# A change to a kernel

A Trainium2 kernel in raw Bass. Each change is traced through the code before it is run; then its result is given, and at the end why.

## The inputs

From the reference program:

~~~python
D_MODEL = 1024
BATCH = 1
SEQ = 512
DEPTH = 2
DEC_BATCH = 8
DEC_SEQ = 16
PAST_LEN = 1024
CHUNK = 64
HEAD_DIM = 64
H_RET = 6
H_SWA = 6
KV_SWA = 2
G_SWA = H_SWA // KV_SWA
H_CA = 4
MIX_WIDTH = (H_RET + H_SWA + H_CA) * HEAD_DIM
SWA_WINDOW = 128
SWA_PREV_CHUNKS = SWA_WINDOW // CHUNK
SWA_ROWS = SWA_PREV_CHUNKS * CHUNK
CA_PREV_CHUNKS = 8
CA_ROWS = CA_PREV_CHUNKS * CHUNK
REL_CLIP = 128
N_REL = 2 * REL_CLIP + 1
D_FF = 2816
CONV_W = 3
EPS = 1e-6
ROPE_BASE = 10000.0
NEG_INF = -1e30
SPLIT_HEADS = (H_RET, H_RET, H_RET, H_RET, H_SWA, KV_SWA, KV_SWA, H_CA, H_CA, H_CA)
SPLIT_SIZES = tuple(h * HEAD_DIM for h in SPLIT_HEADS)
IN_COLS = sum(SPLIT_SIZES)
kernel_name = "hybrid_streaming_encoder_step"
_drawn_inputs = setup_inputs
def setup_inputs(seed: int = 0) -> dict:
    key = jax.random.key(seed)
    ks = jax.random.split(key, 24)
    f32 = jnp.float32
    def nrm(k, shape, scale):
        return jax.random.normal(k, shape, f32) * scale
    swa_rows = min(SWA_ROWS, PAST_LEN)
    ca_rows = min(CA_ROWS, PAST_LEN)
    return {
        "x_prompt": nrm(ks[0], (BATCH, SEQ, D_MODEL), 1.0),
        "x_sample": nrm(ks[1], (DEC_BATCH, DEC_SEQ, D_MODEL), 1.0),
        "cache_swa_k": nrm(ks[2], (DEPTH, DEC_BATCH, swa_rows, KV_SWA, HEAD_DIM), 1.0),
        "cache_swa_v": nrm(ks[3], (DEPTH, DEC_BATCH, swa_rows, KV_SWA, HEAD_DIM), 1.0),
        "cache_ca_k": nrm(ks[4], (DEPTH, DEC_BATCH, ca_rows, H_CA, HEAD_DIM), 1.0),
        "cache_ca_v": nrm(ks[5], (DEPTH, DEC_BATCH, ca_rows, H_CA, HEAD_DIM), 1.0),
        "state_ret": nrm(ks[6], (DEPTH, DEC_BATCH, H_RET, HEAD_DIM, HEAD_DIM), 1.0),
        "state_ffn_conv": nrm(ks[7], (DEPTH, DEC_BATCH, CONV_W - 1, D_FF), 1.0),
        "w_in": nrm(ks[8], (DEPTH, D_MODEL, IN_COLS), D_MODEL ** -0.5),
        "w_out": nrm(ks[9], (DEPTH, MIX_WIDTH, D_MODEL), MIX_WIDTH ** -0.5),
        "attn_sinks": nrm(ks[10], (DEPTH, H_SWA), 0.5),
        "rel_bias_table": nrm(ks[11], (DEPTH, N_REL, H_CA), 0.1),
        "norm_mix": 1.0 + nrm(ks[12], (DEPTH, D_MODEL), 0.01),
        "norm_ffn": 1.0 + nrm(ks[13], (DEPTH, D_MODEL), 0.01),
        "w_gate": nrm(ks[14], (DEPTH, D_MODEL, D_FF), D_MODEL ** -0.5),
        "w_up": nrm(ks[15], (DEPTH, D_MODEL, D_FF), D_MODEL ** -0.5),
        "conv_w": nrm(ks[16], (DEPTH, CONV_W, D_FF), CONV_W ** -0.5),
        "conv_b": nrm(ks[17], (DEPTH, D_FF), 0.01),
        "w_down": nrm(ks[18], (DEPTH, D_FF, D_MODEL), D_FF ** -0.5),
        "norm_final": 1.0 + nrm(ks[19], (D_MODEL,), 0.01),
    }
def setup_inputs(seed=0):
    import zlib
    import numpy as np
    out = dict(_drawn_inputs(seed))
    spreads = {}
    factors = {'attn_sinks': 64.0,
     'rel_bias_table': 4.815,
     'norm_mix': 3.362,
     'norm_ffn': 4.892,
     'conv_b': 7.32,
     'norm_final': 32.353}
    for name, (base, spread) in spreads.items():
        noise = np.random.default_rng([zlib.crc32(name.encode()), seed]).standard_normal(out[name].shape)
        drawn = base * np.exp(spread * noise) if base else spread * noise
        out[name] = jnp.asarray(drawn.astype(out[name].dtype))
    for name, factor in factors.items():
        out[name] = (out[name] * factor).astype(out[name].dtype)
    return out
~~~

## The kernel

This version passes the check below. Parts that the changes do not touch are left out, as marked.

~~~python
import concourse.bass as bass
from concourse import mybir
from contextlib import ExitStack
F32 = mybir.dt.float32
F32R = mybir.dt.float32r
ALU = mybir.AluOpType
ACT = mybir.ActivationFunctionType
AX = mybir.AxisListType
DEPTH, D_MODEL, D_FF, HEAD_DIM = 2, 1024, 2816, 64
SEQ, STREAMS, STEP = 512, 8, 16
P = 128
PROMPT_BLOCKS = SEQ // P
# ... lines 13 to 102 left out
    def wait(self, engine, layer, key):
        engine.wait_ge(self.sem, layer * len(self.keys) + self.place[key])
def build(nc, x_in, consts, w_in, w_out, w_gu, w_down, gains, gain_final, conv_par, sinks, sinks_rows, rel, rel_rows,
# ... lines 106 to 108 left out
    with ctx:
# ... lines 110 to 187 left out
        TAB = sb("TAB", [P, H_CA, CA_CACHE])
        MS = sb("MS", [P, 5, P])
        CO = sb("CO", [P, 4, P])
        with ExitStack() as under:
            QC = sb("QC", [P, STREAMS, 2, 2 * STEP], scope=under)
            ZC = sb("ZC", [P, 4, P], scope=under)
            QS = sb("QS", [P, STREAMS, SWA_ROWS], scope=under)
            PROBS = sb("PROBS", [P, 2, CA_CACHE + STEP], scope=under)
            TURNED = sb("TURNED", [P, 2, 640], scope=under)
        QKT = sb("QKT", [P, 6, FRAMES])
        PSUM = ctx.enter_context(nc.psum_tensor("PSUM", [P, 8, 512], F32))
        def const(name):
            return CONST[:, _C[name][0]:_C[name][1]]
        IDENT, ONES = const("ident"), const("ones")
        WINDOW = const("window")
        raw_loaded = [sem(f"raw_loaded{s}") for s in range(2)]
        hi_ready = [sem(f"hi_ready{s}") for s in range(2)]
        lo_ready = [sem(f"lo_ready{s}") for s in range(2)]
        unit_used = [sem(f"unit_used{s}") for s in range(2)]
        const_loaded, once_loaded, gain_loaded = sem("const_loaded"), sem("once_loaded"), sem("gain_loaded")
        SP_X, ACT_X = (4, 5, 6, 7), (1, 2, 3)
        x_loaded = [sem(f"x_loaded{k}") for k in range(KT)]
        sinks_loaded = sem("sinks_loaded")
        ONCE = 16 * 2
        turned_loaded = sem("turned_loaded")
        states_loaded, rel_loaded, rel_rows_loaded = sem("states_loaded"), sem("rel_loaded"), sem("rel_rows_loaded")
        swa_loaded, swa_values_loaded = sem("swa_loaded"), sem("swa_values_loaded")
        cak_loaded = [sem(f"cak_loaded{s}") for s in range(2)]
        cav_loaded = [sem(f"cav_loaded{s}") for s in range(2)]
        hist_loaded = sem("hist_loaded")
        copied, attention_stored, tails_stored, y_stored = (sem("copied"), sem("attention_stored"),
                                                            sem("tails_stored"), sem("y_stored"))
        STORES = 4
        state_stored = sem("state_stored")
        NORMS = ("mix", "ffn")
        squares_step = signal("squares_step", [(n, k) for n in NORMS for k in range(2 * KT - 1)])
        column_sums = signal("column_sums", NORMS)
        head_raw, head_hi, head_lo = sem("head_raw"), sem("head_hi"), sem("head_lo")
        head_frames_hi, head_frames_lo = sem("head_frames_hi"), sem("head_frames_lo")
        HEAD_FRAMES, HEAD_WIDTH = slice(0, HALF_PROMPT), GROUP_WIDTH[0]
        head_zeros, head_square, head_added = sem("head_zeros"), sem("head_square"), sem("head_added")
        root_ready = signal("root_ready", NORMS)
        rstd_ready = signal("rstd_ready", ("mix columns", "mix", "ffn"))
        normed_hi = signal("normed_hi", [(n, k) for n in NORMS for k in range(KT)])
        normed_lo = signal("normed_lo", [(n, k) for n in NORMS for k in range(KT)])
        residual = sem("residual")
        RESIDUALS = KT * (1 + FFN_HALVES)
        grouped = signal("grouped", [(g, b) for g in range(GROUPS) for b in range(SAMPLE)])
        token_ready = signal("token_ready", [(g, b) for g in range(GROUPS) for b in range(BLOCKS)])
        in_copied = signal("in_copied", range(FEATURES))
        turned = signal("turned", range(BLOCKS))
        qk_ready = signal("qk_ready", range(BLOCKS))
        rotary_step = signal("rotary_step", [(b, s) for b in range(BLOCKS) for s in range(5)])
        zeroed = signal("zeroed", ["retention", "queries", "swa queries", "new rows"])
        jobs, taker = [], {}
        def job(key, engine):
            jobs.append(key)
            taker[key] = engine
        def score_jobs(unit):
            kind, i = unit
            if kind == "swa":
                return [("swa scores", i, kv, g) for g in (0, 2) for kv in range(KV_SWA)]
            if kind == "ca":
                return [("ca scores", i, h) for h in range(H_CA if i else 2)]
            if kind == "swa sample":
                return [("swas scores", a) for a in range(3)]
            return [("cas scores", i, a) for a in range(2)]
        def turn_jobs(unit):
            kind, i = unit
            if kind == "swa":
                return [("swa turn", i, g) for g in range(G_SWA)]
            if kind == "ca":
                return [("ca turn", i, h) for h in range(H_CA if i else 1)]
            if kind == "swa sample":
                return [("swas turn", a) for a in range(4)]
            return [("cas turn", i, a) for a in range(2)]
        def out_jobs(unit):
            kind, i = unit
            if kind == "swa sample":
                return [("swas out", a) for a in range(2)]
# ... lines 268 to 275 stand in the diff
        for u in ATT_UNITS[:2]:
            for k in score_jobs(u):
                job(k, "dve")
        for n in range(-1, len(ATT_UNITS)):
            for u in ATT_UNITS[n + 1:n + 2]:
                for k in turn_jobs(u):
                    job(k, "act")
            for u in ATT_UNITS[n + 3:n + 4]:
                for k in score_jobs(u):
                    job(k, "act" if u[0] == "swa sample" else "dve")
            for u in ATT_UNITS[n + 1:n + 2]:
                for k in repeat_jobs(u):
                    job(k, "act")
            if n == len(ATT_UNITS) - 1:
                for b in range(BLOCKS):
                    job(("mix", b), "dve")
            for u in ATT_UNITS[max(n, 0):n + 1]:
                for k in out_jobs(u):
                    job(k, "dve")
            if n == CAS_BACK:
                job(("cas back",), "dve")
        MIXED_PARTS = [("swa", 0), ("swa", 1), ("sample", 0), ("ca", 0), ("ca", 1)]
        REPEATED = [u for u in ATT_UNITS if repeat_jobs(u)]
        order = {k: n for n, k in enumerate(jobs)}
        FIRST_BANK = (OUT_BANK - len(jobs)) % 8
        att_done = signal("att_done", jobs)
        out_dve = signal("out_dve", [k for k in jobs if taker[k] == "dve"])
        out_act = signal("out_act", [k for k in jobs if taker[k] == "act"])
        mixed_hi = signal("mixed_hi", list(range(BLOCKS)) + MIXED_PARTS)
        mixed_lo = signal("mixed_lo", MIXED_PARTS)
        RET_STEPS = [[("scores", 0)]]
        for b in range(PROMPT_BLOCKS):
            RET_STEPS.append([("state", b), ("out", b), ("scores", b + 1)])
        RET_STEPS += [[("out", SAMPLE), ("sample state", 0)], [("sample state", 1), ("sample state", 2)], []]
        def ret_slots(b):
            return slice(RET_OUT, RET_OUT + 3) if b < SAMPLE else slice(RET_Q, RET_Q + 3)
        RET_JOBS = [k for step in RET_STEPS for k in step]
        RET_BANK = {"scores": 4, "state": 2, "out": 3}
        SAMPLE_STATE_BANK = (2, 6, 7)
        ret_done = signal("ret_done", RET_JOBS)
        ret_dve = signal("ret_dve", [("scores", 0)] + [k for b in range(PROMPT_BLOCKS)
                                                       for k in (("state", b), ("scores", b + 1))]
                         + [("sample state", a) for a in range(3)])
        ret_act = signal("ret_act", [("out", b) for b in range(BLOCKS)])
        def ret_bank(key):
            kind, i = key
            if kind == "scores":
                return PSUM[:, 4:6, 0:384]
            return PSUM[:, SAMPLE_STATE_BANK[i] if kind == "sample state" else RET_BANK[kind], :]
        def taken(key):
            return {"dve": out_dve, "act": out_act}[taker[key]]
        def bank(key, width=512):
            return PSUM[:, (order[key] + FIRST_BANK) % 8, 0:width]
        sinks_negated = sem("sinks_negated")
        def score_parts(u):
            return 2 if u[0] == "swa" or u[0] == "ca" and u[1] else 1
        row_max = signal("row_max", [(u, part) for u in ATT_UNITS if u[0] != "swa" for part in range(score_parts(u))])
        shift_ready = signal("shift_ready", [(u, part) for u in ATT_UNITS if u[0].startswith("swa")
                                             for part in range(score_parts(u))])
        EXPS = {"swa": H_SWA, "ca": H_CA, "swa sample": 0, "ca sample": 3}
        exp_done = signal("exp_done", [(u, h) for u in ATT_UNITS for h in range(EXPS[u[0]])])
        sink_diff = signal("sink_diff", [u for u in ATT_UNITS if u[0] == "swa"])
        sink_exp = signal("sink_exp", [u for u in ATT_UNITS if u[0].startswith("swa")])
        denominator = signal("denominator", [u for u in ATT_UNITS if u[0] != "ca"])
        inverse = signal("inverse", ATT_UNITS)
        inverted = signal("inverted", REPEATED)
        probs_scaled = signal("probs_scaled", [u for u in ATT_UNITS if u[0] == "swa sample"])
        state_sum = signal("state_sum", list(range(PROMPT_BLOCKS)) + [("s", a) for a in range(3)])
        ret_stat = signal("ret_stat", [(b, s) for b in range(BLOCKS) for s in range(5)]
                          + ["variance", "inverse"])
        ret_scaled, ret_gated = signal("ret_scaled", ["scaled"]), signal("ret_gated", ["gated"])
        ret_root = signal("ret_root", ["root"])
        states_zeroed = signal("states_zeroed", ["states"])
        window_added = signal("window_added", ["window"])
        spread_q = signal("spread_q", ["queries"])
        spread_k = signal("spread_k", range(H_RET))
        queries_spread = signal("queries_spread", ["ca", "swa"])
        pool_passed, sync_passed = sem("pool_passed"), sem("sync_passed")
        pads_zeroed, hist_placed = sem("pads_zeroed"), sem("hist_placed")
        gate_copied = sem("gate_copied")
# ... lines 356 to 377 left out
        def product_wait(engine, l, n, extra=0):
# ... lines 379 to 493 left out
        def mixed_part(x, part):
            kind, pair = part
# ... lines 496 to 500 left out
        def mixed_source(part):
            kind, pair = part
# ... lines 503 to 521 left out
        def _(sp):
# ... lines 523 to 536 left out
            for l in range(DEPTH):
# ... lines 538 to 557 left out
                def load_keys(r):
                    att_done.wait(sp, l, ("cas scores", r - 1, 1))
                    for b2 in range(2):
                        sp.dma_start(CAK[:, b2, :, :], ca_kt[l, 2 * r + b2]).then_inc(cak_loaded[b2], 16)
                def load_values(r):
                    att_done.wait(sp, l, ("cas out", r - 1))
# ... lines 564 to 610 left out
        def _(pool):
# ... lines 612 to 656 left out
            for l in range(DEPTH):
# ... lines 658 to 684 left out
                att_done.wait(pool, l, ("cas out", 3))
# ... lines 686 to 761 left out
        def _(act):
# ... lines 763 to 807 left out
            def exps(l, u):
# ... lines 809 to 819 left out
                elif kind == "ca":
# ... lines 821 to 852 left out
            def take_turns(l, u):
                kind, i = u
                for m, k in enumerate(turn_jobs(u)):
# ... lines 856 to 860 left out
                    elif kind == "ca":
# ... lines 862 to 864 left out
                        src, dst = bank(k, 4 * SWA_ROWS), PTS[:, 4 * SWA_ROWS * m:4 * SWA_ROWS * (m + 1)]
                    else:
                        w = P if m else 512
                        src, dst = bank(k, w), TURNED[:, i % 2, 512 * m:512 * m + w]
                    out_act.done(nc.scalar.activation(dst, src, ACT.Copy), k)
            def take_repeat(l, u):
                for k in repeat_jobs(u):
                    n = G_SWA if u[0] == "swa" else H_CA // 2
                    att_done.wait(act, l, k)
                    out_act.done(nc.scalar.activation(repeated(u)[:, 0:n, :], bank(k, P * n)
                                                      .rearrange("p (s n) -> p s n", s=n), ACT.Copy), k)
            act.dma_start(GAIN[:, :, :, :], gains).then_inc(gain_loaded, 16)
            act.dma_start(X[:, 0, :], x_in[:, 0, :]).then_inc(x_loaded[0], 16)
            for k in ACT_X:
                act.dma_start(X[:, k, :], x_in[:, k, :]).then_inc(x_loaded[k], 16)
            act.wait_ge(head_zeros, 1)
            nc.scalar.activation(MEAN[:, 0:1], MS[:, 0, 0:1], ACT.Copy)
            def head_squares(tiles):
                for k in tiles:
                    act.wait_ge(x_loaded[k], 16)
                    nc.scalar.activation(F[:, k, :], X[:, k, :], ACT.Square).then_inc(head_square, 1)
            act.wait_ge(head_raw, 16)
            nc.scalar.activation(WH[:, 0, 0:HEAD_WIDTH], RAW[:, 0, 0:HEAD_WIDTH], ACT.Copy).then_inc(head_hi, 1)
            act.wait_ge(gain_loaded, 16)
            act.wait_ge(x_loaded[0], 16)
            gain = GAIN[:, 0, 0, 0:1]
            nc.scalar.activation(XNH[:, 0, HEAD_FRAMES], X[:, 0, HEAD_FRAMES], ACT.Copy, scale=gain).then_inc(head_frames_hi, 1)
            normed_hi.done(nc.scalar.activation(XNH[:, 0, HEAD_FRAMES.stop:], X[:, 0, HEAD_FRAMES.stop:], ACT.Copy, scale=gain),
                           ("mix", 0))
            act.wait_ge(raw_loaded[0], 16)
            nc.scalar.activation(WH[:, 0, HEAD_WIDTH:], RAW[:, 0, HEAD_WIDTH:], ACT.Copy).then_inc(hi_ready[0], 1)
            norm_hi(0, "mix", 0, KT, [1])
            hi(0, 1)
            norm_hi(0, "mix", 0, KT, range(2, 4))
            head_squares(range(3))
            norm_hi(0, "mix", 0, KT, range(4, KT))
            act.dma_start(CONST[:, :], consts).then_inc(const_loaded, 16)
            head_squares(range(3, 5))
            act.dma_start(SINK[:, :, :], bass.AP(tensor=sinks.tensor, offset=sinks.offset,
                                                 ap=[[0, P], [1, DEPTH * H_SWA]])).then_inc(sinks_loaded, 16)
            act.dma_start(SINKR[0:SWA_ROWS, :], sinks_rows).then_inc(sinks_loaded, 16)
            act.dma_start(GAINF[:, :], gain_final).then_inc(once_loaded, 16)
            act.dma_start(CONVP[:, :, :, :], conv_par).then_inc(once_loaded, 16)
            for l in range(DEPTH):
                for n in range(2, IN_UNITS):
                    hi(l, n, width=unit_width(n))
                    if l == 0 and n == 2:
                        head_squares(range(5, KT - 1))
                    if n == 4:
                        act.wait_ge(const_loaded, 16)
                        norm(l, "mix")
                        rstd_ready.wait(act, l, "mix columns")
                    for g in range(GROUPS):
                        if n == GROUP_UNIT[g] + KT // SLABS:
                            take_group(l, g)
                    f = n - 2 - FEATURE_UNIT
                    if n == FEATURE_UNIT + 1:
                        take_qk(l, 0)
                    if 1 <= f <= BLOCKS:
                        take_retention(l, f - 1)
                    if 0 <= f < PROMPT_BLOCKS:
                        take_qk(l, f + 1)
                for u in ATT_UNITS[:2]:
                    exps(l, u)
                ret_stat.wait(act, l, "variance")
                ret_root.done(nc.scalar.activation(VAR[:, :, :], VAR[:, :, :], ACT.Sqrt), "root")
                for n, u in enumerate(ATT_UNITS):
                    take_turns(l, u)
                    if n and n + 1 != SWA_SAMPLE:
                        for v in ATT_UNITS[n + 1:n + 2]:
                            exps(l, v)
                    if n + 2 == SWA_SAMPLE:
                        exps(l, ATT_UNITS[n + 2])
                    take_repeat(l, u)
                    if n == OUT_WEIGHTS:
                        for m in range(2):
                            hi(l, OUT_UNIT + m)
                for b in range(BLOCKS):
                    att_done.wait(act, l, ("mix", b))
                    src = bank(("mix", b), 3 * P).rearrange("p (t n) -> p t n", t=3)
# ... lines 945 to 951 stand in the diff
                act.wait_ge(once_loaded, ONCE)
                for m in range(2, KT + 1):
                    hi(l, OUT_UNIT + m)
                    if m > 2:
                        norm_hi(l, "ffn", 1, l * RESIDUALS + 2 * KT, [m - 3])
                product_wait(act, l, OUT_UNIT + KT - 1)
                norm_hi(l, "ffn", 1, l * RESIDUALS + 2 * KT, range(EARLY, KT))
                hi(l, FFN_UNIT + 1)
                norm(l, "ffn")
                def block_round(t, name):
                    if name[0] == "a":
                        act.wait_ge(quarters_loaded[t % 2], quarters_count(l, t))
                    else:
                        act.wait_ge(sum_done, sum_count(l, t, name))
                    g, q, h = run_index(t, name), ring_slot(t, name), t // FF_HALF
                    if g >= RING:
                        act.wait_ge(block_used, block_count(l, t, name) - RING)
                    elif q < RING - 1:
                        n = (DOWN_UNIT, KT - 1) if h else (FFN_UNIT, PLAIN - 1)
                        product_wait(act, l, n[0] + q // 2, n[1])
                    elif h:
                        act.wait_ge(block_used, slot_left(l, 0, (q,)))
                    nc.scalar.activation(block_slot(t, name)[0], block_source(t, name), ACT.Copy).then_inc(block_hi, 1)
                def frame_round(name):
                    step = {"b11": 3, "b12": 3, "b21": KT - 1, "b22": KT - 1}.get(name, name)
                    act.wait_ge(frame_step, frame_count(l, step, FRAME_STEPS))
                    if name[0] == "t":
                        product_wait(act, l, FFN_UNIT + 1, PLAIN - 1)
                    out = B12H[:, :, :] if name == "b12" else frame_part(name)[0]
                    nc.scalar.activation(out, frame_source(name), ACT.Copy).then_inc(frame_hi, 1)
                def tap(t):
                    n = l * FF_TILES + t
                    act.wait_ge(hist_placed, n + 1)
                    act.wait_ge(product_done, CREDIT + 2 * n)
                    act.wait_ge(gate_copied, CREDIT + 2 * n + 2)
                    nc.scalar.activation(CT[:, :], GP[:, 2:], ACT.Copy, scale=conv_par_of(l, t)(2)).then_inc(tap_done, 1)
                def gelu(t):
                    act.wait_ge(conv_step, CREDIT + 2 * (l * FF_TILES + t) + 2)
                    nc.scalar.activation(CT[:, :], CT[:, :], ACT.Gelu_apprx_tanh, bias=conv_par_of(l, t)(3))\
                        .then_inc(gelu_done, 1)
                def y_round(t):
                    if t == FF_HALF:
                        product_wait(act, l, DOWN_UNIT + 1, KT - 1)
                    act.wait_ge(product_done, CREDIT + 2 * (l * FF_TILES + t) + 2)
                    nc.scalar.activation(YH[:, t % FF_HALF, :], YT[:, :], ACT.Copy).then_inc(y_hi, 1)
                def take_first(t):
                    act.wait_ge(block_used, block_count(l, t, "a11"))
                    act.wait_ge(folded, 4 * folded_before(l, t))
                    act.wait_ge(up_copied, CREDIT + l * FF_TILES + PLAIN)
                    nc.scalar.activation(RS[:, 0:HALF], block_bank("a11"), ACT.Copy).then_inc(first_taken, 1)
                def take_gate_rows(t):
                    n = l * FF_TILES + t
                    act.wait_ge(block_used, block_count(l, t, "a22"))
                    act.wait_ge(conv_step, CREDIT + 2 * n)
                    act.wait_ge(tails_kept, CREDIT + 2 * n)
                    for a in range(2):
                        for out, src in zip(gate_rows(a), gate_parts(a, PSUM[:, a, 0:HALF])):
                            last = nc.scalar.activation(out, src, ACT.Copy)
                        last.then_inc(gate_copied, 1)
                def take_up_rows(t):
                    n = l * FF_TILES + t
                    act.wait_ge(block_used, block_count(l, t, "a12"))
                    act.wait_ge(product_done, CREDIT + 2 * n)
                    act.wait_ge(up_copied, CREDIT + n)
                    nc.scalar.activation(halves(UT[:, :]), PSUM[:, 2:4, 0:HALF], ACT.Copy).then_inc(up_copied, 1)
                def down_round(j, h, m):
                    if m == 0:
                        act.wait_ge(block_used, slot_left(l, h, (2 * j, 2 * j + 1)))
                    if m and h == FFN_HALVES - 1 and l == DEPTH - 1:
                        n = DOWN_UNIT + j
                        act.wait_ge(raw_loaded[n % 2], 16 * unit_use(l, n, FFN_EXTRA + m) + 16)
                        act.wait_ge(block_used, block_count(l, *LAYER_BLOCKS[-1]))
                        nc.scalar.activation(kept_weights(m, j)[0], RAW[:, n % 2, 0:DOWN_SPLIT[j] * P], ACT.Copy)\
                            .then_inc(hi_ready[n % 2], 1)
                        return
                    hi(l, DOWN_UNIT + j, h * FFN_EXTRA + m, DOWN_SPLIT[j] * P)
                hi(l, FFN_UNIT + 2, 0)
                tap(0)
                hi(l, FFN_UNIT + 3, 0)
                gelu(0)
# ... lines 1032 to 1132 left out
        def _(dve):
# ... lines 1134 to 1161 left out
            def take(l, key, instruction):
                return out_dve.done(instruction, key)
# ... lines 1164 to 1281 left out
            def place_ca_queries(l):
# ... lines 1283 to 1288 left out
                queries_spread.done(last, "ca")
# ... lines 1290 to 1300 left out
            def take_scores(l, u):
                kind, i = u
                if kind == "swa":
                    count, w0 = swa_keys(i)
                    scores = PS[:, :].rearrange("p (h n) -> p h n", h=H_SWA)[:, :, w0:]
                    for part, (g, first, end) in enumerate(((0, 0, 4), (2, 4, 6))):
# ... lines 1307 to 1315 left out
                        out_dve.wait(dve, l, k)
                        shift = small(u, "shift", 6)[:, first:end]
                        shift_ready.done(nc.vector.scalar_tensor_tensor(
                            out=shift, in0=shift, scalar=-1.0, in1=NSINK[:, bass.ds(l, 1), first:end]
                            .rearrange("p a h -> p (a h)"), op0=ALU.mult, op1=ALU.min), (u, part))
# ... lines 1321 to 1324 left out
                elif kind == "ca":
# ... lines 1326 to 1328 left out
                    for h, k in enumerate(score_jobs(u)):
# ... lines 1330 to 1335 left out
                        if h % 2:
                            first, end = (h - 1, h + 1) if i else (0, H_CA)
                            shift = small(u, "shift", 4)[:, first:end]
                            out_dve.wait(dve, l, k)
# ... lines 1340 to 1352 left out
                else:
                    p, top = sample_probs(i), small(u, "shift", 8)
                    for a, k in enumerate(score_jobs(u)):
                        att_done.wait(dve, l, k)
                        cols = slice(CA_CACHE, CA_WIDTH) if a else slice(0, CA_CACHE)
                        if a:
                            out_dve.wait(dve, l, score_jobs(u)[0])
                        take(l, k, biased_scores(p[:, cols], bank(k, STEP if a else CA_CACHE), STAB[:, cols],
                                                 top[:, 1 + a:2 + a], top[:, 1:2] if a else LOWEST))
                    out_dve.wait(dve, l, score_jobs(u)[-1])
                    row_max.done(nc.vector.tensor_scalar(top[:, 0:1], top[:, 2:3], -1.0, None, ALU.mult), (u, 0))
            def finish_probs(l, u):
# ... lines 1365 to 1373 left out
                if u in REPEATED[3:]:
                    out_dve.wait(dve, l, out_jobs(REPEATED[REPEATED.index(u) - 3])[0])
# ... lines 1376 to 1381 left out
                elif kind == "ca":
# ... lines 1383 to 1403 left out
            def take_out(l, u):
                kind, i = u
                for a, k in enumerate(out_jobs(u)):
                    att_done.wait(dve, l, k)
                    if kind in ("swa", "ca"):
# ... lines 1409 to 1446 left out
            for l in range(DEPTH):
# ... lines 1448 to 1470 left out
                for n, u in enumerate(ATT_UNITS):
# ... lines 1472 to 1491 left out
                    if n == CAS_BACK:
                        att_done.wait(dve, l, ("cas back",))
                        for h2 in range(2):
                            rows = slice(64 * h2, 64 * h2 + 64)
                            src = bank(("cas back",)).rearrange("p (b a h t) -> p h a b t", b=STREAMS, a=2, h=2)[rows, h2]
                            last = nc.vector.tensor_copy(MS[rows, 3:5, :].rearrange("p a (b t) -> p a b t", t=STEP), src)
                        take(l, ("cas back",), last)
                for part in MIXED_PARTS:
                    mixed_hi.wait(dve, l, part)
                    mixed_lo.done(nc.vector.tensor_tensor(mixed_part(XNL, part), mixed_source(part),
                                                          mixed_part(XNH, part).bitcast(F32), ALU.subtract), part)
# ... lines 1503 to 1794 left out
        def _(pe):
# ... lines 1796 to 1977 left out
            def scores(l, u):
# ... lines 1979 to 1994 left out
                for a, key in enumerate(score_jobs(u)):
                    free_bank(l, key)
                    if kind == "ca":
# ... lines 1998 to 2011 left out
                    else:
                        for b2 in range(2):
                            b = 2 * i + b2
                            if a == 0:
                                queries_spread.wait(pe, l, "ca")
# ... lines 2017 to 2023 left out
            def turns(l, u):
                kind, i = u
                for a, key in enumerate(turn_jobs(u)):
# ... lines 2027 to 2034 left out
                    elif kind == "ca":
# ... lines 2036 to 2059 left out
            def outs(l, u):
                kind, i = u
                for a, key in enumerate(out_jobs(u)):
# ... lines 2063 to 2070 left out
                                probs = PTS[:, :].rearrange("p (g n) -> p g n", g=G_SWA)[:, :, 256 * kv + P * kb:][:, :, 0:P]
                                last = mm(bank(key, G_SWA * P)[rows].rearrange("p (g n) -> p g n", g=G_SWA),
                                          T[:, i - 1 + kb, SWA_V, rows], probs, start=kb == first, stop=kb == 1)
                    elif kind == "ca":
                        for pair in range(H_CA // 2):
                            for kb in range(i + 1):
                                for a2 in range(2):
                                    rows = slice(64 * a2, 64 * a2 + 64)
                                    c = P * ((i + 1) * (2 * pair + a2) + kb)
                                    last = mm(bank(key)[rows, P * pair:P * pair + P], T[:, kb, CA_V + pair, rows],
                                              ca_turned(i)[:, c:c + P], start=kb == 0, stop=kb == i)
                    elif kind == "swa sample":
                        pe.wait_ge(swa_values_loaded, 16 * (l + 1))
                        first = SWA_ROWS * (STREAMS + 4 * a)
                        mm(bank(key, 4 * SWA_ROWS), T[:, SAMPLE, SWA_V, :], PTS[:, first:first + 4 * SWA_ROWS], stop=False)
                        for b in range(4 * a, 4 * a + 4):
                            last = mm(bank(key)[:, SWA_ROWS * (b - 4 * a):SWA_ROWS * (b - 4 * a + 1)], SWV[:, b, :],
                                      PTS[:, SWA_ROWS * b:SWA_ROWS * (b + 1)], start=False, stop=b == 4 * a + 3)
                    else:
                        for b2 in range(2):
                            pe.wait_ge(cav_loaded[b2], 16 * (4 * l + i + 1))
                        for tb in range(5):
                            for b2 in range(2):
                                for pair in range(2):
                                    r0 = 32 * (2 * b2 + pair)
                                    c = P * tb + r0
                                    v = (CAV[:, b2, tb, P * pair:P * (pair + 1)] if tb < 4
                                         else T[:, SAMPLE, CA_V + pair, :])
                                    last = mm(bank(key, P)[r0:r0 + 32], TURNED[:, i % 2, c:c + 32], v, start=tb == 0, stop=tb == 4)
                    att_done.done(last, key)
            def turn_retention(l):
                ret_gated.wait(pe, l, "gated")
                for b in range(BLOCKS):
                    key = ("mix", b)
                    free_bank(l, key)
                    for c in range(3):
                        last = nc.tensor.transpose(bank(key)[:, P * c:P * c + P], T[:, b, ret_slots(b).start + c, :], IDENT)
                    att_done.done(last, key)
            for s in unit_used:
                nc.tensor.sem_inc(s, CREDIT)
            pe.wait_ge(head_zeros, 1)
            for _ in range(3):
                nc.tensor.matmul(PSUM[:, 6, :], MS[:, 0, :], MS[:, 0:4, :].rearrange("p a n -> p (a n)"), start=True, stop=True)
            for l in range(DEPTH):
                for g in range(GROUPS):
                    for kk in range(KT // SLABS):
                        token_products(l, g, kk, (lambda k: normed_lo.wait(pe, l, ("mix", k))) if g == 0 else None,
                                       sums=g == 0 and kk == 3)
                turn(l, 0)
                token_ready.wait(pe, l, (VALUES, 2))
                for f in range(FEATURES):
                    for e in range(f):
                        if FEATURE_BANK[e] == FEATURE_BANK[f] and FEATURE_BANK[f] not in FEATURE_BANK[e + 1:f]:
                            in_copied.wait(pe, l, e)
                    if FEATURE_BANK[f] == 6:
                        qk_ready.wait(pe, l, SAMPLE)
                    product(l, FEATURE_UNIT + f, mixed, FEATURE_BANK[f])
                    retention_step(l, f)
                ret_dve.wait(pe, l, ("sample state", 2))
                turns(l, ATT_UNITS[0])
                in_copied.wait(pe, l, FEATURES - 1)
                scores(l, ATT_UNITS[2])
                for n, u in enumerate(ATT_UNITS):
                    for v in ATT_UNITS[n + 1:n + 2]:
                        turns(l, v)
                    for v in ATT_UNITS[n + 3:n + 4]:
                        scores(l, v)
                    for v in ATT_UNITS[n + 1:n + 2]:
                        repeats(l, v)
                    if n == len(ATT_UNITS) - 1:
                        turn_retention(l)
                    outs(l, u)
                    if n == CAS_BACK:
                        free_bank(l, ("cas back",))
                        out_dve.wait(pe, l, ("cas out", 3))
                        for i in range(4):
                            last = nc.tensor.transpose(bank(("cas back",))[:, P * i:P * (i + 1)], CO[:, i, :], IDENT)
                        att_done.done(last, ("cas back",))
                def first_out_product():
                    n, (h0, l0) = OUT_UNIT, (WH[:, OUT_UNIT % 2, :], WL[:, OUT_UNIT % 2, :])
# ... lines 2151 to 2157 stand in the diff
                        for x, weights in ((XNH, (h0, l0)), (XNL, (h0,))):
                            if x is XNL and low:
                                mixed_lo.wait(pe, l, low)
                            elif x is XNL:
                                out_dve.wait(pe, l, ("mix", SAMPLE))
                            for k in tiles:
                                for w in weights:
                                    for a in range(2):
                                        last = nc.tensor.matmul(PSUM[:, OUT_BANK + a, 0:HALF], w[:, P * k:P * (k + 1)],
                                                                x[:, k, HALF * a:HALF * (a + 1)],
                                                                start=k == 0 and x is XNH and w is h0,
                                                                stop=k == KT - 1 and x is XNL)
                    last.then_inc(unit_used[n % 2], 1)
                first_out_product()
                for m in range(1, KT):
                    if m >= 2:
                        pe.wait_ge(residual, l * RESIDUALS + KT + m - 1)
                    product(l, OUT_UNIT + m, mixed, OUT_BANK + 2 * (m % 2))
                def gate(f, ready=None):
                    pe.wait_ge(gate_copied, CREDIT + 2 * (l * FF_TILES + f))
                    product(l, FFN_UNIT, normed_ffn, 0, f, ready=ready)
                def up(f):
                    pe.wait_ge(up_copied, CREDIT + l * FF_TILES + f)
                    product(l, FFN_UNIT + 1, normed_ffn, 2, f)
                def block_product(t, name, moving, out, start, stop):
                    pe.wait_ge(block_lo, block_count(l, t, name))
                    if t <= PLAIN + 2:
                        pe.wait_ge(frame_lo, frame_count(l, moving, FRAME_PARTS))
                    wh, wl = block_slot(t, name)
                    for k in range(KT // 2):
                        xh, xl = frame_tile(moving, k)
                        for p, (w, x) in enumerate(((wh, xh), (wh, xl), (wl, xh))):
                            last = nc.tensor.matmul(out, w[:, P * k:P * (k + 1)], x,
                                                    start=start and k == 0 and p == 0,
                                                    stop=stop and k == KT // 2 - 1 and p == 2)
                    return last
                def folded_block(t, name):
                    block_product(t, name, MOVING[name], block_bank(name), True, True).then_inc(block_used, 1)
                def direct_block(t, name, first_bank):
                    block_product(t, name, f"b{name[2]}1", PSUM[:, first_bank, 0:HALF], name[2] == "1", name[2] == "2")
                    block_product(t, name, f"b{name[2]}2", PSUM[:, first_bank + 1, 0:HALF], name[2] == "1", name[2] == "2")\
                        .then_inc(block_used, 1)
                def gate_and_up(t):
                    n, i, taken = l * FF_TILES + t, folded_before(l, t), 4 * (folded_before(l, t) - 1)
                    behind_direct = t - 1 in DIRECT or t == PLAIN
                    if behind_direct:
                        pe.wait_ge(gate_copied, CREDIT + 2 * n)
                    if i:
                        pe.wait_ge(first_taken, i)
                    if t == FF_HALF:
                        pe.wait_ge(residual, l * RESIDUALS + 3 * KT - 1)
                    if t in DIRECT:
                        if i:
                            pe.wait_ge(folded, taken + 1)
                        direct_block(t, "a21", 0)
                        direct_block(t, "a22", 0)
                        if behind_direct:
                            pe.wait_ge(up_copied, CREDIT + n)
                        if i:
                            pe.wait_ge(folded, taken + 3)
                        direct_block(t, "a11", 2)
                        direct_block(t, "a12", 2)
                        return
                    folded_block(t, "a11")
                    if i:
                        pe.wait_ge(folded, taken + 1)
                    folded_block(t, "s2")
                    if behind_direct:
                        pe.wait_ge(up_copied, CREDIT + n)
                    if i:
                        pe.wait_ge(folded, taken + 3)
                    if t == FF_HALF:
                        pe.wait_ge(residual, l * RESIDUALS + 3 * KT)
                    folded_block(t, "s1")
                    folded_block(t, "s3")
                    if i:
                        pe.wait_ge(folded, taken + 4)
                    folded_block(t, "a12")
                    pe.wait_ge(gate_copied, CREDIT + 2 * n)
                    folded_block(t, "a22")
# ... lines 2238 to 2346 left out
    L, S = DEPTH, STREAMS
# ... lines 2348 to 2444 left out
~~~

## The check

Each version is built for the chip and then run in the instruction-level simulator with its race detector on. The run must end, and the outputs must be finite and agree with the reference within bounds. A version can fail by a data race, a semaphore race, a deadlock, NaN or inf, wrong values, a read of memory that it has not written, or a refusal by the build. The simulator fills memory that was never written with NaN and refuses most reads of bytes that still belong to an earlier tile. The race detector takes semaphore waits and drains, with what follows from them, as order. Queue order serves between TensorE's matmuls and transposes, except in the row-tile case below; on another engine it does not order a compute instruction's write after an earlier compute instruction's read, whatever the distance. It also counts as data races, when nothing orders them, two engines on one PSUM bank and 32-partition quadrant, reads included; two matmuls from different row tiles of one tiling mode into one bank and quadrant; and two Pool instructions in which different Q7 cores both read or both write the same 16 partitions, the cores being counted from each operand's start partition. A wait on an engine's compute instruction covers its earlier compute instructions. Most reads of SBUF or PSUM bytes last written under another tensor's name are refused, padding included.

## Change 1, to the kernel above

~~~diff
--- before.py
+++ after.py
@@ -268,8 +268,8 @@
             return [({"swa": "swa out", "ca": "ca out", "ca sample": "cas out"}[kind], i)]
         def repeat_jobs(unit):
             return [("repeat", *unit)] if unit[0] in ("swa", "ca") else []
-        ATT_UNITS = [("ca sample", 0), ("ca", 0), ("ca sample", 1), ("swa", 1), ("ca sample", 2), ("swa", 2), ("ca sample", 3),
-                     ("swa sample", 0), ("ca", 2), ("swa", 3), ("ca", 3), ("swa", 0), ("ca", 1)]
+        ATT_UNITS = [("ca sample", 0), ("ca", 0), ("ca sample", 1), ("swa", 1), ("ca sample", 2), ("swa", 2), ("ca", 2),
+                     ("swa sample", 0), ("ca", 3), ("swa", 3), ("ca sample", 3), ("swa", 0), ("ca", 1)]
         OUT_WEIGHTS = 9
         CAS_BACK = ATT_UNITS.index(("ca sample", 3)) + 2
         SWA_SAMPLE = ATT_UNITS.index(("swa sample", 0))
@@ -945,7 +945,9 @@
                     mixed_hi.done(nc.scalar.activation(mixed_cols(XNH, b, 0, 3), src, ACT.Copy), b)
                 att_done.wait(act, l, out_jobs(ATT_UNITS[-1])[-1])
                 for part in MIXED_PARTS:
-                    if part[0] != "sample":
+                    if part[0] == "sample":
+                        out_dve.wait(act, l, ("cas back",))
+                    else:
                         out_dve.wait(act, l, out_jobs((part[0], 1 if part[0] == "ca" else 0))[0])
                     mixed_hi.done(nc.scalar.activation(mixed_part(XNH, part), mixed_source(part), ACT.Copy), part)
                 act.wait_ge(state_stored, 16 * (l + 1))
@@ -2151,7 +2153,7 @@
                     last_unit = ATT_UNITS[-1]
                     pe.wait_ge(lo_ready[n % 2], CREDIT + unit_use(l, n) + 1)
                     out_act.wait(pe, l, repeat_jobs(last_unit)[0])
-                    out_dve.wait(pe, l, out_jobs(ATT_UNITS[-2])[-1])
+                    out_dve.wait(pe, l, ("cas back",))
                     for tiles, high, low in ((range(3), SAMPLE, None), (range(3, 3 + G_SWA), ("sample", 0), ("sample", 0)),
                                              (range(3 + G_SWA, KT), ("ca", 1), ("ca", 1))):
                         mixed_hi.wait(pe, l, high)
~~~

### Trace

1. Hunks in order.
 - ATT_UNITS: ("ca",2) moves from index 8 to 6, ("ca",3) from 10 to 8, ("ca sample",3) from 6 to 10. This touches `jobs`, the bank rotation, CAS_BACK, REPEATED, PROBS, TURNED, CO and MS.
 - ACT MIXED_PARTS loop: the "sample" part gains a wait on out_dve ("cas back",).
 - PE `first_out_product`: the out_dve wait moves from the out of ATT_UNITS[-2] to ("cas back",).

2. Derived constants. CAS_BACK is 10 + 2 = 12, which is len(ATT_UNITS) - 1; it was 8. SWA_SAMPLE stays 7, and the swa units stay at 3, 5, 9 and 11. The set of jobs is unchanged, so len(jobs) and FIRST_BANK are too.

3. Does PE issue in job order at n = 12? The list gives five mix jobs, ("ca out",1), then ("cas back",). PE runs `turn_retention(l)`, `outs(l, u)`, then the CAS_BACK block: same order. On DVE that block stands inside the loop, after the unseen lines 1472-1491 and directly before `for part in MIXED_PARTS`, so the mix and out takes can only precede it.

4. Banks for the out projection. Counted from the end: cas back -1, ca out 1 -2, mix 4..0 at -3..-7, swa out 0 at -8, repeat of ca 1 at -9. By FIRST_BANK, OUT_BANK is the bank of job -8, and OUT_BANK+1 that of -7. Previously these were repeat (-8) and swa out 0 (-7). Is mix 0's bank free of both readers? DVE's read is covered by `out_dve.wait(pe, l, ("cas back",))`, a later out_dve value. ACT's read increments mixed_hi, and PE executes `mixed_hi.wait(pe, l, SAMPLE)` before its first matmul, covering b = 0..4. Swa out 0 is also below cas back. The m = 1 product takes the banks of -6 and -5 (mix 1, mix 2), covered likewise. The retained repeat wait is harmless.

5. MS. DVE writes `MS[rows, 3:5, :]` at cas back, now after swa out 0, so the old transitive cover is lost. ACT's new `out_dve.wait(act, l, ("cas back",))` precedes the sample activation. DVE's low-part read follows `mixed_hi.wait(dve, l, part)`, which is reached only after that wait. Next layer's MS writes come after the same DVE wait.

6. Cycle at the tail? ACT waits for cas back only after the mix rounds. DVE needs mix, ca out 1 and att_done of cas back. PE needs for cas back `out_dve.wait(pe, l, ("cas out", 3))`, taken at n = 10, and the bank of job -8 before it, repeat ca 1, which ACT takes at n = 12 before its mix rounds. No wait points backwards.

7. Bank rotation where counts moved. n = 3 now has four ca 2 scores instead of two. Out swa 1 there reuses repeat swa 1's bank, which ACT takes on its trip n = 3. At n = 4 swas score 0 reuses ca 2 score 0, taken by DVE before. At n = 5: ca 2 turns (4), ca 3 scores (4), repeat ca 2 reuses the first turn, taken by ACT at n = 6 before take_repeat. That is the old n = 7 pattern. ACT at n = 5 runs `exps` for ca 2, then for the sample unit, then take_repeat(swa 2): the job order, and its ca 2 needs come from scores already issued at n = 3.

8. REPEATED becomes ca0, swa1, swa2, ca2, ca3, swa3, swa0, ca1. `REPEATED.index(u) - 3` gives ca3 behind swa1 (index 3), swa3 behind swa2 (5), ca1 behind ca3 (8): all outs of earlier trips, so the slots rotate without a cycle.

9. Turned buffers. The sample turns fill PTS in four parts, each `4 * SWA_ROWS` wide; swa 2 last read it at n = 5, before PE's turns at n = 6, so att_done of the turn covers that. Adjacent units now are ca 2 / swa sample / ca 3 / swa 3. Is `ca_turned(i)` separate from PTS? Its definition is left out. Formerly swa sample / ca 2 / swa 3 / ca 3 were adjacent too, and no two swa-type or two ca units adjoin now.

10. PROBS and TURNED alternate on i % 2 in unchanged sample order. CO[:, 3] is written at n = 10 and read at n = 12. The loads of round 3 wait on round 2 only. Pool's `("cas out", 3)` wait comes later; what Pool does after it is left out.

11. Weighing: the riskiest access is the out product's first write to the bank of mix 0, closed by the cas back wait with `mixed_hi.wait(pe, l, SAMPLE)`. The MS read is closed by the new ACT wait. The remaining risk sits in unseen lines: Pool behind cas out 3, and the ca buffers. The forecast is a pass.

Verdict before the run: it passes the check (chance of passing: 73 in 100).

### Result

The version passed the check. It also gave the right result on a Trainium2 chip.

## Why change 1 passed

A near version failed with a data race:

~~~text
PsumBankConflict: PSUM bank conflict (core 0): PE WRITE(PSUM) and the earlier DVE READ(PSUM) both use PSUM bank 5, partitions 0-31, and nothing orders them: the earlier instruction is DVE instruction #304 and engine PE is only synchronized with DVE instructions through #303.
Prior Instruction I-4227 : DVE TensorTensor wait:S[mixed_hi]>=1 out=[dt.float32r@XNL_set:[[5120, 128], [640, 3], [1, 128]]] in=[dt.float32@PSUM_set+2560:[[4096, 128], [1, 384]], dt.float32@XNH_set:[[5120, 128], [640, 3], [1, 128]]] op=AluOpType.subtract  update:S[out_dve]++1
[cut]
~~~

From that version to this one:

~~~diff
--- before.py
+++ after.py
@@ -2154,5 +2154,5 @@
                     pe.wait_ge(lo_ready[n % 2], CREDIT + unit_use(l, n) + 1)
                     out_act.wait(pe, l, repeat_jobs(last_unit)[0])
-                    out_dve.wait(pe, l, out_jobs(ATT_UNITS[-2])[-1])
+                    out_dve.wait(pe, l, ("cas back",))
                     for tiles, high, low in ((range(3), SAMPLE, None), (range(3, 3 + G_SWA), ("sample", 0), ("sample", 0)),
                                              (range(3 + G_SWA, KT), ("ca", 1), ("ca", 1))):
~~~

The easiest place to break was the first output product. With `("cas back",)` now last in `jobs`, counting back gives ca out 1 at -2, mix 4 to mix 0 at -3 to -7, and swa out 0 at -8. By `FIRST_BANK`, -8 falls on OUT_BANK and -7 on OUT_BANK+1.

The near version waited only for `out_jobs(ATT_UNITS[-2])[-1]`, swa out 0, which comes before mix 0 on `out_dve`. Its `mixed_hi.wait(pe, l, high)` covers the ACT copies, but not DVE's own subtract from the bank. The wait on `("mix", SAMPLE)` comes only before the XNL matmuls, after the XNH ones have written.

The message fits. DVE #304 reads PSUM_set+2560 (2560/512 = bank 5), waits `S[mixed_hi]>=1` and updates out_dve; PE is ordered only through #303. The PE write is likely the first `HALF` product into OUT_BANK+1; the message does not name it.

`out_dve.wait(pe, l, ("cas back",))` waits for a later out_dve value, so it covers mix 0. The rule, that two engines may not touch one PSUM bank and quadrant unordered, is stated by the message and by the Trainium skill's page on PSUM, which tells of a `PSUM_COLLISION` error. The near version on a chip: not run.

The trace in hindsight. The forecast was right. Step 4 decided it: it put mix 0 in OUT_BANK+1, separated ACT's read from DVE's, and closed the second with the cas back wait. Recounted, job -8 is swa out 0, -7 mix 0, -9 repeat ca 1; before the change -8 was the repeat and -7 swa out 0. The rotations of step 7 also recount correctly. 

Steps 3, 9 and 10 rested partly on left-out lines: DVE's mix takes, the definition of `ca_turned`, the PROBS and CO accesses, and Pool's work after cas out 3. The pass settles these doubts for the run: none raised a race or a deadlock.

To carry over. When a reordering shifts a rotating PSUM bank assignment, recount which job last held each bank that a later product writes. Check that the product waits for every engine that reads that bank: here a wait covering ACT's copy did not cover DVE's subtract.
